# Per-parity completion semaphores for the residual gathers, first-half gathers and output stores of the fused mixture-of-experts tail

A Trainium2 kernel in raw Bass, reviewed for correctness before it was run.

## The reference

~~~python
import math
import jax, jax.numpy as jnp
from jax import lax
import numpy as np
D_MODEL = 1024
BATCH = 1
SEQ = 4096
DEPTH = 1
DEC_BATCH = 8
DEC_SEQ = 16
PAST_LEN = 1024
CHUNK = 64
SSD_WIDTH = D_MODEL // 2
SSD_HEAD_DIM = 64
SSD_HEADS = SSD_WIDTH // SSD_HEAD_DIM
SSD_GROUPS = 2
SSD_HEADS_PER_GROUP = SSD_HEADS // SSD_GROUPS
SSD_STATE = 128
CONV_WIDTH = 4
CONV_DIM = SSD_WIDTH + 2 * SSD_GROUPS * SSD_STATE
GMLP_WIDTH = D_MODEL - SSD_WIDTH
GMLP_GROUPS = 8
GMLP_GROUP_DIM = GMLP_WIDTH // GMLP_GROUPS
GMLP_CHUNK = 128
IN_PROJ = SSD_WIDTH + CONV_DIM + SSD_HEADS + 2 * GMLP_WIDTH
N_EXPERT_GROUPS = 4
EXPERTS_PER_GROUP = 8
N_EXPERTS = N_EXPERT_GROUPS * EXPERTS_PER_GROUP
TOP_K_IN_GROUP = 2
D_EXPERT = 256
MOE_BLOCK = 128
EPS = 1e-6
kernel_name = "hybrid_ssd_gmlp_hmoe_stream_step"
def rms_norm(x, g):
    xf = x.astype(jnp.float32)
    y = xf * lax.rsqrt(jnp.mean(xf * xf, axis=-1, keepdims=True) + EPS)
    return (y * g.astype(jnp.float32)).astype(x.dtype)
def layer_norm(x, g, b):
    xf = x.astype(jnp.float32)
    mu = jnp.mean(xf, axis=-1, keepdims=True)
    var = jnp.mean(jnp.square(xf - mu), axis=-1, keepdims=True)
    y = (xf - mu) * lax.rsqrt(var + EPS) * g.astype(jnp.float32) + b.astype(jnp.float32)
    return y.astype(x.dtype)
def causal_conv(xbc, prev, w, b):
    l = xbc.shape[1]
    xpad = jnp.concatenate([prev.astype(xbc.dtype), xbc], axis=1)
    out = b.astype(xbc.dtype) + sum(xpad[:, k:k + l] * w[k].astype(xbc.dtype) for k in range(CONV_WIDTH))
    return jax.nn.silu(out), xpad[:, -(CONV_WIDTH - 1):]
def ssd_scan(x, dt, a, bmat, cmat, h0, chunk):
    bsz, l = x.shape[:2]
    nc = l // chunk
    G, R, P, N = SSD_GROUPS, SSD_HEADS_PER_GROUP, SSD_HEAD_DIM, SSD_STATE
    f32 = jnp.float32
    xr = x.reshape(bsz, nc, chunk, G, R, P).astype(f32)
    dtr = dt.reshape(bsz, nc, chunk, G, R).astype(f32)
    bm = bmat.reshape(bsz, nc, chunk, G, N).astype(f32)
    cm = cmat.reshape(bsz, nc, chunk, G, N).astype(f32)
    a_dt = jnp.moveaxis(dtr * a.reshape(G, R).astype(f32), 2, -1)
    a_cs = jnp.cumsum(a_dt, axis=-1)
    xdt = xr * dtr[..., None]
    mask = jnp.tril(jnp.ones((chunk, chunk), dtype=bool))
    seg = a_cs[..., :, None] - a_cs[..., None, :]
    decay = jnp.where(mask, jnp.exp(jnp.where(mask, seg, 0.0)), 0.0)
    cb = jnp.einsum("bclgn,bcsgn->bcgls", cm, bm)
    y_diag = jnp.einsum("bcgls,bcgrls,bcsgrp->bclgrp", cb, decay, xdt)
    decay_to_end = jnp.exp(a_cs[..., -1:] - a_cs)
    chunk_states = jnp.einsum("bcsgn,bcgrs,bcsgrp->bcgrpn", bm, decay_to_end, xdt)
    chunk_decay = jnp.exp(a_cs[..., -1])
    def step(h, inp):
        st, dec = inp
        return h * dec[..., None, None] + st, h
    h_final, h_prev = lax.scan(step, h0.astype(f32),
                               (jnp.moveaxis(chunk_states, 1, 0), jnp.moveaxis(chunk_decay, 1, 0)))
    h_prev = jnp.moveaxis(h_prev, 0, 1)
    y_off = jnp.einsum("bclgn,bcgrpn,bcgrl->bclgrp", cm, h_prev, jnp.exp(a_cs))
    y = (y_diag + y_off).reshape(bsz, l, SSD_HEADS, P)
    return y, h_final
def hier_moe(h, w_rg, b_rg, w_re, b_re, w_gate, w_up, w_down):
    T = h.shape[0]
    f32 = jnp.float32
    hf = h.astype(f32)
    g_logits = hf @ w_rg.astype(f32) + b_rg.astype(f32)
    g_prob = jax.nn.softmax(g_logits, axis=-1)
    g_sel = jnp.argmax(g_logits, axis=-1)
    p_group = jnp.take_along_axis(g_prob, g_sel[:, None], axis=1)
    e_logits = (hf @ w_re.astype(f32) + b_re.astype(f32)).reshape(T, N_EXPERT_GROUPS, EXPERTS_PER_GROUP)
    e_sel_logits = jnp.take_along_axis(e_logits, g_sel[:, None, None], axis=1)[:, 0]
    top_val, top_idx = lax.top_k(e_sel_logits, TOP_K_IN_GROUP)
    weights = p_group * jax.nn.softmax(top_val, axis=-1)
    expert_idx = (g_sel[:, None] * EXPERTS_PER_GROUP + top_idx).astype(jnp.int32)
    S = T * TOP_K_IN_GROUP
    flat_e = expert_idx.reshape(S)
    flat_w = weights.reshape(S)
    order = jnp.argsort(flat_e)
    sorted_e = flat_e[order]
    counts = jnp.bincount(flat_e, length=N_EXPERTS)
    padded = (counts + MOE_BLOCK - 1) // MOE_BLOCK * MOE_BLOCK
    start = jnp.cumsum(counts) - counts
    pend = jnp.cumsum(padded)
    pstart = pend - padded
    dest = pstart[sorted_e] + jnp.arange(S, dtype=jnp.int32) - start[sorted_e]
    n_blocks = (S + MOE_BLOCK - 1) // MOE_BLOCK + N_EXPERTS
    n_slots = n_blocks * MOE_BLOCK
    slot_tok = jnp.full((n_slots,), T, jnp.int32).at[dest].set((order // TOP_K_IN_GROUP).astype(jnp.int32))
    slot_w = jnp.zeros((n_slots,), f32).at[dest].set(flat_w[order])
    block_e = jnp.minimum(jnp.searchsorted(pend, jnp.arange(n_blocks) * MOE_BLOCK, side="right"), N_EXPERTS - 1)
    h_pad = jnp.concatenate([h, jnp.zeros((1, h.shape[1]), h.dtype)], axis=0)
    def run_block(args):
        toks, e = args
        xb = h_pad[toks]
        return (jax.nn.silu(xb @ w_gate[e]) * (xb @ w_up[e])) @ w_down[e]
    ys = lax.map(run_block, (slot_tok.reshape(n_blocks, MOE_BLOCK), block_e))
    ys = ys.reshape(n_slots, -1) * slot_w[:, None].astype(ys.dtype)
    out = jnp.zeros((T + 1, ys.shape[1]), ys.dtype).at[slot_tok].add(ys)[:T]
    return out.astype(h.dtype)
def layer_forward(x, conv_prev, ssm_prev, norm1_g, w_in, conv_w, conv_b, dt_bias, a_log, d_skip,
                  ssm_norm_g, ln_v_g, ln_v_b, w_spatial, b_spatial, w_out, norm2_g,
                  w_rg, b_rg, w_re, b_re, w_gate, w_up, w_down):
    bsz, l = x.shape[:2]
    h = rms_norm(x, norm1_g)
    proj = h @ w_in.astype(h.dtype)
    z, xbc, dt_raw, gu, gv = jnp.split(
        proj, [SSD_WIDTH, SSD_WIDTH + CONV_DIM, SSD_WIDTH + CONV_DIM + SSD_HEADS,
               SSD_WIDTH + CONV_DIM + SSD_HEADS + GMLP_WIDTH], axis=-1)
    xbc_act, conv_new = causal_conv(xbc, conv_prev, conv_w, conv_b)
    xs, bm, cm = jnp.split(xbc_act, [SSD_WIDTH, SSD_WIDTH + SSD_GROUPS * SSD_STATE], axis=-1)
    dt = jax.nn.softplus(dt_raw.astype(jnp.float32) + dt_bias.astype(jnp.float32))
    a = -jnp.exp(a_log.astype(jnp.float32))
    h0 = ssm_prev.reshape(bsz, SSD_GROUPS, SSD_HEADS_PER_GROUP, SSD_HEAD_DIM, SSD_STATE)
    xh = xs.reshape(bsz, l, SSD_HEADS, SSD_HEAD_DIM)
    y, h_final = ssd_scan(xh, dt, a, bm.reshape(bsz, l, SSD_GROUPS, SSD_STATE),
                          cm.reshape(bsz, l, SSD_GROUPS, SSD_STATE), h0, min(CHUNK, l))
    y = y + xh.astype(jnp.float32) * d_skip.astype(jnp.float32)[:, None]
    gated = (y.reshape(bsz, l, SSD_WIDTH) * jax.nn.silu(z.astype(jnp.float32)))
    gated = gated.reshape(bsz, l, SSD_GROUPS, SSD_WIDTH // SSD_GROUPS)
    gated = gated * lax.rsqrt(jnp.mean(gated * gated, axis=-1, keepdims=True) + EPS)
    ssd_out = (gated.reshape(bsz, l, SSD_WIDTH) * ssm_norm_g.astype(jnp.float32)).astype(x.dtype)
    gu = jax.nn.gelu(gu)
    gv = layer_norm(jax.nn.gelu(gv), ln_v_g, ln_v_b)
    span = min(GMLP_CHUNK, l)
    nc = l // span
    w_s = jnp.tril(w_spatial[:, :span, :span]).astype(gv.dtype)
    v = gv.reshape(bsz, nc, span, GMLP_GROUPS, GMLP_GROUP_DIM)
    mixed = jnp.einsum("hts,bcshd->bcthd", w_s, v) + b_spatial[:, :span].T.astype(gv.dtype)[None, None, :, :, None]
    gmlp_out = (gu * mixed.reshape(bsz, l, GMLP_WIDTH)).astype(x.dtype)
    x = x + jnp.concatenate([ssd_out, gmlp_out], axis=-1) @ w_out.astype(x.dtype)
    h2 = rms_norm(x, norm2_g).reshape(bsz * l, D_MODEL)
    x = x + hier_moe(h2, w_rg, b_rg, w_re, b_re, w_gate, w_up, w_down).reshape(bsz, l, D_MODEL)
    ssm_new = h_final.reshape(bsz, SSD_HEADS, SSD_HEAD_DIM, SSD_STATE)
    return x, conv_new, ssm_new, gv
def setup_inputs(seed: int = 0) -> dict:
    key = jax.random.key(seed)
    ks = jax.random.split(key, 32)
    f32 = jnp.float32
    def nrm(k, shape, scale):
        return jax.random.normal(k, shape, f32) * scale
    dt0 = jnp.exp(jax.random.uniform(ks[6], (DEPTH, SSD_HEADS), f32, math.log(1e-3), math.log(1e-1)))
    return {
        "x_prompt": nrm(ks[0], (BATCH, SEQ, D_MODEL), 1.0),
        "x_sample": nrm(ks[1], (DEC_BATCH, DEC_SEQ, D_MODEL), 1.0),
        "cache_conv": nrm(ks[2], (DEPTH, DEC_BATCH, CONV_WIDTH - 1, CONV_DIM), 1.0),
        "state_ssm": nrm(ks[3], (DEPTH, DEC_BATCH, SSD_HEADS, SSD_HEAD_DIM, SSD_STATE), 0.5),
        "norm1_g": 1.0 + nrm(ks[4], (DEPTH, D_MODEL), 0.05),
        "w_in": nrm(ks[5], (DEPTH, D_MODEL, IN_PROJ), D_MODEL ** -0.5),
        "conv_w": nrm(ks[7], (DEPTH, CONV_WIDTH, CONV_DIM), CONV_WIDTH ** -0.5),
        "conv_b": nrm(ks[8], (DEPTH, CONV_DIM), 0.02),
        "dt_bias": dt0 + jnp.log(-jnp.expm1(-dt0)),
        "a_log": jnp.log(jax.random.uniform(ks[9], (DEPTH, SSD_HEADS), f32, 1.0, 16.0)),
        "d_skip": 1.0 + nrm(ks[10], (DEPTH, SSD_HEADS), 0.1),
        "ssm_norm_g": 1.0 + nrm(ks[11], (DEPTH, SSD_WIDTH), 0.05),
        "ln_v_g": 1.0 + nrm(ks[12], (DEPTH, GMLP_WIDTH), 0.05),
        "ln_v_b": nrm(ks[13], (DEPTH, GMLP_WIDTH), 0.02),
        "w_spatial": nrm(ks[14], (DEPTH, GMLP_GROUPS, GMLP_CHUNK, GMLP_CHUNK), GMLP_CHUNK ** -0.5),
        "b_spatial": 1.0 + nrm(ks[15], (DEPTH, GMLP_GROUPS, GMLP_CHUNK), 0.1),
        "w_out": nrm(ks[16], (DEPTH, D_MODEL, D_MODEL), D_MODEL ** -0.5),
        "norm2_g": 1.0 + nrm(ks[17], (DEPTH, D_MODEL), 0.05),
        "w_router_group": nrm(ks[18], (DEPTH, D_MODEL, N_EXPERT_GROUPS), D_MODEL ** -0.5),
        "b_router_group": nrm(ks[19], (DEPTH, N_EXPERT_GROUPS), 0.01),
        "w_router_expert": nrm(ks[20], (DEPTH, D_MODEL, N_EXPERTS), D_MODEL ** -0.5),
        "b_router_expert": nrm(ks[21], (DEPTH, N_EXPERTS), 0.01),
        "w_gate": nrm(ks[22], (DEPTH, N_EXPERTS, D_MODEL, D_EXPERT), D_MODEL ** -0.5),
        "w_up": nrm(ks[23], (DEPTH, N_EXPERTS, D_MODEL, D_EXPERT), D_MODEL ** -0.5),
        "w_down": nrm(ks[24], (DEPTH, N_EXPERTS, D_EXPERT, D_MODEL), D_EXPERT ** -0.5),
        "final_norm_g": 1.0 + nrm(ks[25], (D_MODEL,), 0.05),
    }
def reference(x_prompt, x_sample, cache_conv, state_ssm, norm1_g, w_in, conv_w, conv_b, dt_bias, a_log,
              d_skip, ssm_norm_g, ln_v_g, ln_v_b, w_spatial, b_spatial, w_out, norm2_g,
              w_router_group, b_router_group, w_router_expert, b_router_expert,
              w_gate, w_up, w_down, final_norm_g):
    yp, ys = x_prompt, x_sample
    conv_p, ssm_p, conv_s, ssm_s, v_s = [], [], [], [], []
    for i in range(DEPTH):
        lw = (norm1_g[i], w_in[i], conv_w[i], conv_b[i], dt_bias[i], a_log[i], d_skip[i], ssm_norm_g[i],
              ln_v_g[i], ln_v_b[i], w_spatial[i], b_spatial[i], w_out[i], norm2_g[i],
              w_router_group[i], b_router_group[i], w_router_expert[i], b_router_expert[i],
              w_gate[i], w_up[i], w_down[i])
        conv0 = jnp.zeros((yp.shape[0], CONV_WIDTH - 1, CONV_DIM), yp.dtype)
        ssm0 = jnp.zeros((yp.shape[0], SSD_HEADS, SSD_HEAD_DIM, SSD_STATE), jnp.float32)
        yp, cp, hp, _ = layer_forward(yp, conv0, ssm0, *lw)
        ys, cs, hs, vs = layer_forward(ys, cache_conv[i], state_ssm[i], *lw)
        conv_p.append(cp)
        ssm_p.append(hp)
        conv_s.append(cs)
        ssm_s.append(hs)
        v_s.append(vs)
    y_prompt = rms_norm(yp, final_norm_g)
    y_sample = rms_norm(ys, final_norm_g)
    conv_prompt = jnp.stack(conv_p)
    ssm_prompt = jnp.stack(ssm_p)
    conv_sample = jnp.stack(conv_s)
    ssm_sample = jnp.stack(ssm_s)
    gmlp_v_sample = jnp.stack(v_s)
    return (y_prompt, y_sample, conv_prompt, ssm_prompt, conv_sample, ssm_sample, gmlp_v_sample)
_drawn_inputs = setup_inputs
def setup_inputs(seed=0):
    import zlib
    import numpy as np
    out = dict(_drawn_inputs(seed))
    spreads = {}
    factors = {'ln_v_b': 2.873, 'b_router_group': 5.424, 'b_router_expert': 6.399}
    for name, (base, spread) in spreads.items():
        noise = np.random.default_rng([zlib.crc32(name.encode()), seed]).standard_normal(out[name].shape)
        drawn = base * np.exp(spread * noise) if base else spread * noise
        out[name] = __import__('jax').numpy.asarray(drawn.astype(out[name].dtype))
    for name, factor in factors.items():
        out[name] = (out[name] * factor).astype(out[name].dtype)
    return out
~~~

## The kernel before

This version failed with a semaphore race:

~~~text
SemaphoreRace: Pool (I-21895) increments semaphore 245:x2_back from 16 to 32 and is not ordered after DVE (I-19314)'s wait for it >= 16, which can be met by Pool (I-21872) (incremented it to 16) and also by this update: on hardware the wait may pass after either.
~~~

Parts that the change does not touch are left out, as marked.

~~~python
from contextlib import ExitStack
import concourse.bass as bass
from concourse import mybir
F32 = mybir.dt.float32
I32 = mybir.dt.int32
U32 = mybir.dt.uint32
ALU = mybir.AluOpType
ACT = mybir.ActivationFunctionType
AX = mybir.AxisListType
P = 128
D = 1024
KD = D // P
SEQ = 4096
NP = SEQ // P
NT = NP + 1
T = NT * P
SB, SL = 8, 16
H, HD = 8, 64
G, N = 2, 128
W = H * HD
CD = W + 2 * G * N
CB = CD // P
CW = 4
INP = W + CD + H + 2 * W
COL_Z, COL_X, COL_DT, COL_GU, COL_GV = 0, W, W + CD, W + CD + H, W + CD + H + W
NG, EG = 4, 8
NE = NG * EG
DE = 256
NR = NG + NE
R_G1, R_CBIAS, R_CW = 0, KD, KD + CB
R_BSP = R_CW + CW * CB
R_SG = R_BSP + H
R_BSS = R_SG + W // P
NROW = R_BSS + H
N_ROWS = 6
N_CONST = 3 + 2 + 3 + 2 + 1
W_GROUPS = ((COL_X, 512), (COL_X + 512, 512 + H), (COL_GU, 512), (COL_GV, 512), (COL_Z, 512))
NINIT = NE * T // P // 8
NBLK = 2 * T // P + NE
EPS = 1e-6
ARTANH = (2.000000007681758, 0.6666632164140268, 0.40024595229739224, 0.27965157758356346, 0.28157778304302755)
BIG = 1e30
class Steps:
    def __init__(self, eng, sem, fence=lambda n, k: None):
        self.eng, self.sem, self.base, self.n, self.fence = eng, sem, 0, 0, fence
    def inc(self, ins):
        self.n += 1
        ins.then_inc(self.sem, 1)
    def wait(self):
        self.eng.wait_ge(self.sem, self.base + self.n)
        self.fence(self.base, 0)
    def link(self, ins):
# ... lines 53 to 58 left out
    def loop_end(self, turns):
        assert self.n == self.per_turn, (self.n, self.per_turn)
        self.base, self.n = self.before + turns * self.per_turn, 0
def after(eng, sem, n):
    if isinstance(n, int) and n <= 0:
        return
    eng.wait_ge(sem, n)
LATER = 8192
DVE_TURN, POOL_TURN = 104, 32
GB = 4
WSLOTS = 4
def build(nc, x_prompt, x_sample, cache_conv, state_ssm, norm1_g, w_in, conv_w, conv_b, dt_bias, a_log,
          d_skip, ssm_norm_g, ln_v_g, ln_v_b, w_spatial, b_spatial, w_out, norm2_g,
          w_rg, b_rg, w_re, b_re, w_gate, w_up, w_down, final_norm_g,
          y_prompt, y_sample, conv_prompt, ssm_prompt, conv_sample, ssm_sample, gmlp_v_sample):
    ctx = ExitStack()
    with ctx:
        def sb(name, shape, dt=F32):
            return ctx.enter_context(nc.sbuf_tensor(name, shape, dt))
        def ps(name, shape):
            return ctx.enter_context(nc.psum_tensor(name, shape, F32))
        def sem(name):
            return ctx.enter_context(nc.semaphore(name))
        x2_d = nc.dram_tensor("x2_rows", [T, D], F32).ap()
        h2_d = nc.dram_tensor("h2_rows", [T + P, D], F32).ap()
        first_d = nc.dram_tensor("first_rows", [T, D], F32).ap()
        slot_d = nc.dram_tensor("slot_tokens", [NE * T + P, 2], F32).ap()
        W_IN = KD * INP
        ARENA = W_IN + KD * D
# ... lines 88 to 106 left out
        aneg_b = sb("aneg_b", [P, H])
        rb_b = sb("rb_b", [P, NR])
        wr_sb = sb("wr_sb", [P, KD, NR])
        wsT = sb("wsT", [P, H, P])
        slot_init = sb("slot_init", [P, NINIT, 2])
        cols = sb("cols", [P, NROW])
        x_in = [sb(f"x_in{u}", [P, D]) for u in range(2)]
        x_res = [sb(f"x_res{u}", [P, D]) for u in range(2)]
        hT = [sb(f"hT{u}", [P, KD, P]) for u in range(2)]
        xbc = sb("xbc", [P, CD])
        xT = sb("xT", [P, CB, P + CW - 1])
        xc = sb("xc", [P, CB, P])
        xtok = sb("xtok", [P, W])
        btok = sb("btok", [P, G * N])
        gu = [sb("gu", [P, W])] * 2
        zz = [sb("zz", [P, W])] * 2
        gv = sb("gv", [P, W])
        dec = sb("dec", [P, H, P])
        cbm = sb("cbm", [P, G, P])
        xdt = sb("xdt", [P, W])
        xw = sb("xw", [P, W])
        state = sb("state", [P, W])
        yb = sb("yb", [P, W])
        tmp = sb("tmp", [P, W])
        ycat = sb("ycat", [P, D])
        tT = sb("tT", [P, KD, P])
        h2 = sb("h2", [P, D])
        rows = h2[0:NROW, 0:P]
        iota_i = ycat[:, 0:NR + 1].bitcast(I32)
        place_i = ycat[:, 64:64 + NINIT].bitcast(I32)
        slots32 = ycat[:, 0:NE].bitcast(I32)
        dt_t = sb("dt_t", [P, H])
        adt = sb("adt", [P, H])
        dtw = sb("dtw", [P, 8, H])
        e_in = sb("e_in", [P, 3 * H])
        e_out = sb("e_out", [P, 3 * H])
        bn6 = sb("bn6", [P, 6])
        mv = sb("mv", [P, 2])
        sq = sb("sq", [P, 4])
        rs = sb("rs", [P, 8])
        lgs = sb("lgs", [P, NR])
        rt = sb("rt", [P, 16])
        gex = sb("gex", [P, NG + 1])
        gexo = sb("gexo", [P, NG + 1])
        eqt = sb("eqt", [P, NE])
        em = sb("em", [P, NE])
        oh = sb("oh", [P, 3, NE])
        rk = sb("rk", [P, NE])
        carry = sb("carry", [P, NE])
        slots = sb("slots", [P, 6], I32)
        slots_f = slots[:, :].bitcast(F32)
        spare = sb("spare", [P, 4])
        tab = sb("tab", [P, 4, P], I32)
        misc = sb("misc", [P, 2], I32)
        tcol = sb("tcol", [P, 4])
        tok0 = sb("tok0", [P, 1])
        row_i = sb("row_i", [P, 1], I32)
        tok_i = sb("tok_i", [P, P], I32)
        wt = sb("wt", [P, P])
        hb2 = [gv[:, 0:DE], gv[:, DE:2 * DE]]
        PB = [ps(f"PB{u}", [P, 512]) for u in range(2)]
        TB = [ps(f"TB{u}", [P, 4, P]) for u in range(2)]
        SS = ps("SS", [P, 2, 512])
        YB = ps("YB", [P, 512])
        MB = ps("MB", [P, 512])
        dt_p, acs_p, tot_p = MB[:, 0:H], MB[:, H:2 * H], MB[:, 2 * H:3 * H]
        cb_p = MB[:, 32:32 + G * P]
        lg_p, rk_p, cnt_p = MB[:, 288:288 + NR], MB[:, 324:324 + NE], MB[:, 356:356 + NE]
        sd_p = MB[:, 400:400 + 4 * SB]
        smp_bank = [SS[:, 0, :], SS[:, 1, :], YB[:, :]]
        names = """consts w_scaled eout_a cols_full cols_out ws_full ws_out
            xsq_ready xr_ready x_scaled xT_full xT_out
            proj0 proj1 proj_gv proj_gu proj_z xbc0_out xbc1_out gv_out gu_out z_out
            xbcT_full xbcT_out halo_saved conv_done zs_ready xc_ready cb_done xb_full xb_out
            dt_done dt_read lg_read cb_read rank_read dtneg_ready dtexp_ready dtrec_ready dt_ready trid_ready acs_done bcast_done
            ein_ready eout_ready seg_done decay_ready dec_ready xw_ready
            mixed_done bn_ready vr_ready v_ready ycat_hi
            ydiag_done yoff_done states_done state_ready gated_ready ysq_ready yr_ready ycat_ready
            ycT_full ycT_out out0 out1 x2_half x2sq_ready x2r_ready h2_ready
            h2T_full h2T_out logits_done gexin_ready gexout_ready pick_ready rank_done slots_ready
            smp_zero smp_cache_T smp_cache_out smp_ws_T smp_ws_out smp_st_T smp_st_out smp_masks smp_dec_full
            smp_dec_out smp_new stateT_full stateT_out
            tab_cols tab_rows rows_ready lists_T lists_out tables gx_T gx_out0 gx_out1 gu_full silu_out hb_ready hbT_full hbT_out
            dn_full dn_out0 dn_out1 idx_out x2_added first_added fin_mean fin_sq fin_r fin_out all_stored""".split()
        s = {n: sem(n) for n in names}
        x_loaded = [sem(f"x_loaded{u}") for u in range(2)]
        res_loaded = [sem(f"res_loaded{u}") for u in range(2)]
        win_loaded = [sem(f"win_loaded{k}") for k in range(len(W_GROUPS))]
        rows_loaded, const_loaded, wout_loaded = sem("rows_loaded"), sem("const_loaded"), sem("wout_loaded")
        lists_set, scattered = sem("lists_set"), sem("scattered")
        x2_stored, h2_stored = sem("x2_stored"), sem("h2_stored")
        convp_stored, convs_stored, ssm_stored = (sem(n) for n in ("convp_stored", "convs_stored", "ssm_stored"))
        smp_loaded = sem("smp_loaded")
        w_loaded, wd_loaded = sem("w_loaded"), sem("wd_loaded")
        lists_loaded = sem("lists_loaded")
        gathered = [sem(f"gathered{n}") for n in range(GB)]
        first_kept, first_back, x2_back, y_stored = (sem(n) for n in ("first_kept", "first_back", "x2_back", "y_stored"))
        gf_loaded, slots_set = (sem(n) for n in ("gf_loaded", "slots_set"))
        dve_step, pool_step = sem("dve_step"), sem("pool_step")
        x_tiles = x_prompt.rearrange("a (t p) d -> (a t) p d", p=P)
        y_tiles = y_prompt.rearrange("a (t p) d -> (a t) p d", p=P)
        x2_tiles = x2_d.rearrange("(t p) d -> t p d", p=P)
        h2_tiles = h2_d.rearrange("(t p) d -> t p d", p=P)
        def at_tile(tiles, t):
            if isinstance(t, int):
                return tiles[t, :, :]
            return tiles[bass.ds(t, 1), :, :].rearrange("a p d -> (a p) d")
        def input_tile(t):
            if isinstance(t, int) and t == NP:
                return x_sample.rearrange("b l d -> (b l) d")
            return at_tile(x_tiles, t)
        used = [0]
        def flat_of(ap):
            return ap.rearrange("p a b -> p (a b)")
        def take(n):
            used[0] += n
            assert used[0] <= ARENA, used[0]
            return arena[:, used[0] - n:used[0]]
        CMW = SB * (P + SL)
        st_old = take(SB * W).rearrange("p (q b n) -> p q b n", q=SB, b=4)
        st_T = take(SB * W).rearrange("p (q w) -> p q w", q=SB)
        cmask = take(G * CMW).rearrange("p (g w) -> p g w", g=G)
        bmask = take(G * SB * N).rearrange("p (g q n) -> p g q n", g=G, q=SB)
        wsT_s = take(H * P).rearrange("p (h t) -> p h t", h=H)
        ws_nat = take(H * P).rearrange("p (h t) -> p h t", h=H)
        xT_s = take(CB * SB * (SL + CW - 1)).rearrange("p (b q l) -> p b q l", b=CB, q=SB)
        cache_sb = take(CD)
        adt_e = take(W)
        st_dec = take(4 * SB)
        sample_end = used[0]
        used[0] = 0
        WSLOT = KD * 2 * DE + 2 * D
        SLOT_AT = [(k + WSLOTS - 1) % WSLOTS * WSLOT for k in range(WSLOTS)]
        SLOT = [arena[:, a:a + WSLOT] for a in SLOT_AT]
        assert sample_end <= SLOT_AT[0], sample_end
        used[0] = WSLOTS * WSLOT
        gf_b = take(D)
        f_buf = [take(D) for _ in range(2)]
        m_buf = [take(D), xbc[:, :]]
        xr_buf = [flat_of(xT[:, :, :])[:, 0:D], g2_b[:, :]]
        def half(b):
            return slice(4 * b, 4 * b + 4)
        def flat(ap):
            return ap.rearrange("p a b -> p (a b)")
        class Turn:
            def __init__(self, j, u):
                self.j, self.u = j, u
                self.i = 2 * j + u
                n = self.i if isinstance(self.i, int) else None
                self.first, self.sample, self.end = n == 0, n == NP, n == NT
                self.prev = not self.first
                self.next, self.next2, self.next3 = (n is None or n + k <= NP for k in (1, 2, 3))
        def over_tiles(eng, turn, steps=None, per_turn=0):
            turn(Turn(0, 0))
            turn(Turn(0, 1))
            last = NP // 2 - 2
            if steps:
                steps.loop_begin(per_turn)
            with eng.Fori(1, last) as j:
                if steps:
                    steps.loop_at(j - 1)
                turn(Turn(j, 0))
                turn(Turn(j, 1))
            if steps:
                steps.loop_end(last - 1)
            for i in range(2 * last, NT + 1):
                turn(Turn(i // 2, i % 2))
        def transpose8(pe, src, waits, done):
            for b in range(2):
                for sm, n in waits(b):
                    after(pe, s[sm], n)
                for k in range(4):
                    mm = nc.tensor.transpose(TB[b][:, k, :], src(4 * b + k), ident[:])
                mm.then_inc(s[done], 1)
        def block_of(t):
            return lambda c: t[:, c * P:(c + 1) * P]
        def project(pe, u, out, col, n, done, waits):
            for sm, v in waits:
                pe.wait_ge(s[sm], v)
            for k in range(KD):
                mm = nc.tensor.matmul(out, hT[u][:, k, :], w_in_sb[:, k, col:col + n], start=k == 0, stop=k == KD - 1)
            mm.then_inc(s[done], 1)
        def pe_turn(pe, tn):
            i, j, u = tn.i, tn.j, tn.u
            v = 1 - u
            if tn.end:
                pe_end(pe, tn)
                return
            if tn.sample:
                pe_sample_setup(pe)
            before = (lambda b: [("xT_out", 3 + b)]) if tn.first else \
                (lambda b: [("smp_st_out", SB - 1 + b)]) if tn.sample else (lambda b: [("ycT_out", 2 * i - 1 + b)])
            transpose8(pe, block_of(xbc), lambda b: [(f"xbc{b}_out", i + 1)] + before(b), "xbcT_full")
# ... lines 300 to 405 left out
        def pe_sample_setup(pe):
            pe.wait_ge(smp_loaded, 16 * (SB + 2))
            pe.wait_ge(s["state_ready"], NP + 1)
            R = SB * (CW - 1)
# ... lines 410 to 563 left out
        def act_sample_setup(act):
            R = SB * (CW - 1)
# ... lines 566 to 602 left out
        V = nc.vector
# ... lines 604 to 1012 left out
        TAB_SLOT, TAB_NTH, TAB_EXPERT, TAB_PEND = 0, 1, 2, 3
# ... lines 1014 to 1018 left out
        y_buf = [x_res[0][:, :], x_res[1][:, :], flat(tT[:, :, :]), flat(wsT[:, :, :])]
        first_i, last_i, smp_i = (lng_b[:, k * P:(k + 1) * P].bitcast(I32) for k in range(3))
        SURE = 2 * T // P // 2
        PAIRS = NBLK // 2
# ... lines 1023 to 1026 left out
        def over_pairs(eng, step):
            used = pairs_used(eng)
            for j in range(PAIRS):
                if j < SURE:
                    step(2 * j)
                    step(2 * j + 1)
                else:
                    with eng.If(j < used):
                        step(2 * j)
                        step(2 * j + 1)
            return used
        def dve_tables(dve, st):
            nb, some, pend, pstart, nth = (eqt[:, :], em[:, :], oh[:, 0, :], oh[:, 1, :], oh[:, 2, :])
# ... lines 1040 to 1050 left out
            st.inc(V.tensor_tensor(pstart, pend, nb, ALU.subtract))
            st.link(V.memset(some[:, 0:1], 1.0))
            st.link(V.tensor_scalar(ebase, ebase, float(NE - 1), float(-NE), ALU.min, ALU.add))
            oe = lgs[:, 0:NE]
            st.link(V.tensor_scalar(oe, iota_e[:, :], ebase, None, ALU.is_equal))
            st.link(V.tensor_tensor(oe, oe, pstart, ALU.mult))
            st.link(V.tensor_reduce(start, oe, AX.X, ALU.add))
            st.link(V.tensor_tensor(place, tok0[:, :], start, ALU.subtract))
            st.link(V.tensor_scalar(place, place, float(T // P), float(NE * T // P), ALU.min, ALU.add))
            V.scalar_tensor_tensor(out=row_i[:, :], in0=ebase, scalar=float(T // P), in1=place, op0=ALU.mult,
                                   op1=ALU.add).then_inc(s["rows_ready"], 1)
            st.inc(V.tensor_tensor_scan(out=nth, data0=ones[:, 0:NE], data1=some, initial=0.0, op0=ALU.mult, op1=ALU.add))
            st.link(V.tensor_tensor(cmp, cmp, some, ALU.mult))
            st.inc(V.tensor_reduce(kth, cmp, AX.X, ALU.add))
            st.link(V.tensor_scalar(last, nth[:, NE - 1:NE], -1.0, None, ALU.add))
            st.link(V.tensor_tensor(kth, kth, last, ALU.min))
            st.inc(V.tensor_scalar(tcol[:, 1:2], kth, 1.0, None, ALU.add))
            st.link(V.tensor_scalar(ni[:, 0:1], kth, float(WSLOTS - 1), None, ALU.add))
            st.link(V.tensor_scalar(ni[:, 0:1], ni[:, 0:1], WSLOTS - 1, None, ALU.bitwise_and))
            st.inc(V.tensor_scalar(tcol[:, 0:1], ni[:, 0:1], float(WSLOT), None, ALU.mult))
            st.link(V.tensor_scalar(cmp, nth, tok0[:, :], None, ALU.is_le))
            st.inc(V.tensor_reduce(start, cmp, AX.X, ALU.add))
            st.link(V.tensor_scalar(last, tok0[:, :], 1.0, None, ALU.add))
            st.inc(V.tensor_scalar(tcol[:, 2:3], start, float(NE - 1), None, ALU.min))
            st.link(V.tensor_scalar(cmp, nth, last, None, ALU.is_le))
            st.link(V.tensor_tensor(cmp, cmp, pend, ALU.mult))
            st.link(V.tensor_reduce(start, cmp, AX.X, ALU.max))
            V.tensor_scalar(tcol[:, 3:4], start, 1.0, None, ALU.add).then_inc(s["tab_cols"], 1)
            st.inc(V.tensor_copy(misc[:, 1:2], nth[:, NE - 1:NE]))
            st.link(V.tensor_scalar(misc[:, 0:1], pend[:, NE - 1:NE], 1.0, None, ALU.add))
            st.link(V.tensor_scalar(misc[:, 0:1], misc[:, 0:1], 1, None, ALU.logical_shift_right))
            dve.wait_ge(s["tab_rows"], 1)
            V.tensor_copy(tab[0:1, :, :], MB[0:1, :].rearrange("p (a b) -> p a b", a=4)).then_inc(s["tables"], 1)
            dve.wait_ge(s["lists_T"], 1)
            st.link(V.tensor_copy(first_i, PB[1][:, 0:P]))
            V.tensor_scalar(tok_i[:, :], first_i, LATER - 1, None, ALU.bitwise_and).then_inc(s["lists_out"], 1)
            V.tensor_copy(wt[:, :], PB[1][:, P:2 * P]).then_inc(s["lists_out"], 1)
            early, last_f = lnb_b[:, 0:P], lnb_b[:, P:2 * P]
            st.link(V.tensor_copy(last_f, first_i))
            st.link(V.tensor_scalar(early, last_f, float(LATER), 2.0 * LATER, ALU.is_lt, ALU.mult))
            st.link(V.scalar_tensor_tensor(out=last_f, in0=last_f, scalar=float(-LATER), in1=early, op0=ALU.add, op1=ALU.add))
            st.inc(V.tensor_copy(last_i, last_f))
            st.link(V.tensor_scalar(early, last_f, float(SEQ), 2.0 * LATER, ALU.is_lt, ALU.mult))
            st.link(V.scalar_tensor_tensor(out=last_f, in0=last_f, scalar=float(-SEQ), in1=early, op0=ALU.add, op1=ALU.add))
            V.tensor_copy(smp_i, last_f).then_inc(s["idx_out"], 1)
        def sp_phase2(sp):
            def of(x, e):
                return x[0, e, :, :] if isinstance(e, int) else x[0, bass.ds(e, 1), :, :].rearrange("a k n -> (a k) n")
            def load_gate_up(e, slot):
                gup = SLOT[slot][:, 0:KD * 2 * DE].rearrange("p (k n) -> p k n", k=KD)
                sp.dma_start(gup[:, :, 0:DE], of(w_gate, e).rearrange("(k p) n -> p k n", p=P)).then_inc(w_loaded, 16)
                sp.dma_start(gup[:, :, DE:], of(w_up, e).rearrange("(k p) n -> p k n", p=P)).then_inc(w_loaded, 16)
            def load_down(e, slot):
                dn = SLOT[slot][:, KD * 2 * DE:].rearrange("p (k n) -> p k n", k=2)
                sp.dma_start(dn, of(w_down, e).rearrange("(k p) n -> p k n", p=P)).then_inc(w_loaded, 16)
            sp.wait_ge(s["x2_half"], 2 * NT)
            sp.dma_start(gf_b, final_norm_g.rearrange("(a n) -> a n", a=1).broadcast_to([P, D])).then_inc(gf_loaded, 16)
            load_gate_up(0, 0)
            load_down(0, 0)
            store_states(sp)
            sp.wait_ge(s["tables"], 1)
            sp.wait_ge(ssm_stored, 32)
            experts = sp.value_load(misc[0:1, 1:2], min_val=1, max_val=NE)
            for k in range(1, NE):
                with sp.If(k < experts):
                    expert = entry(sp, TAB_EXPERT, k, 0, NE - 1)
                    sp.wait_ge(w_loaded, 48 * k)
                    if k >= WSLOTS:
                        before = entry(sp, TAB_PEND, k - WSLOTS, 1, NBLK + 1)
                        sp.wait_ge(s["gu_full"], before)
                        load_gate_up(expert, k % WSLOTS)
                        sp.wait_ge(s["dn_full"], before)
                        load_down(expert, k % WSLOTS)
                    else:
                        load_gate_up(expert, k)
                        load_down(expert, k)
        def pool_phase2(pool):
            pool.wait_ge(s["rows_ready"], 1)
            pool.wait_ge(scattered, 32 * NT)
            nc.gpsimd.indirect_dma_start(out=list_rows, out_offset=None, in_=slot_d.rearrange("(r n) a -> r (n a)", n=P),
                                         in_offset=bass.IndirectOffsetOnAxis(ap=row_i[:, 0:1], axis=0)).then_inc(lists_loaded, 16)
            pool.wait_ge(s["lists_out"], 2)
            pool.wait_ge(s["tables"], 1)
            pool.wait_ge(h2_stored, 16 * (NT + 1))
            def rows_of(dram, out, index, b, done, last=T - 1):
                nc.gpsimd.indirect_dma_start(out=out, out_offset=None, in_=dram, bounds_check=last, oob_is_err=False,
                                             in_offset=bass.IndirectOffsetOnAxis(ap=index[:, b:b + 1], axis=0)).then_inc(done, 16)
            def rows_to(dram, src, index, b, done, last=T - 1):
                nc.gpsimd.indirect_dma_start(out=dram, in_=src, in_offset=None, bounds_check=last, oob_is_err=False,
                                             out_offset=bass.IndirectOffsetOnAxis(ap=index[:, b:b + 1], axis=0)).then_inc(done, 16)
            def gather(b):
                n = b % GB
                after(pool, s["gx_T"], 2 * (b - GB + 1))
                rows_of(h2_d[:, :], g_buf[n], tok_i, b, gathered[n], T + P - 1)
            def residual(b):
                after(pool, s["x2_added"], b - 1)
                rows_of(x2_d[:, :], xr_buf[b % 2], last_i, b, x2_back)
            def earlier(b):
                after(pool, first_kept, 16 * b)
                after(pool, s["fin_sq"], b - 1)
                rows_of(first_d[:, :], m_buf[b % 2], last_i, b, first_back)
            def step(b):
                for k in range(2):
                    pool.wait_ge(s[f"dn_out{k}"], b + 1)
                rows_to(first_d[:, :], y_buf[b % GB], first_i, b, first_kept)
                gather(b + 3)
                residual(b + 1)
                pool.wait_ge(s["fin_sq"], b + 1)
                r = rs[:, b % 2:b % 2 + 1]
                nc.gpsimd.tensor_scalar(r, sq[:, b % 2:b % 2 + 1], 1.0 / D, EPS, ALU.mult, ALU.add).then_inc(s["fin_mean"], 1)
                pool.wait_ge(s["fin_mean"], b + 1)
                nc.gpsimd.tensor_tensor(r, r, neg_half[:, 0:1], ALU.pow).then_inc(s["fin_r"], 1)
                earlier(b + 1)
                pool.wait_ge(s["fin_out"], b + 1)
                rows_to(y_prompt.rearrange("a n d -> (a n) d"), f_buf[b % 2], last_i, b, y_stored, SEQ - 1)
                rows_to(y_sample.rearrange("a n d -> (a n) d"), f_buf[b % 2], smp_i, b, y_stored, P - 1)
                if b % 2 and b // 2 >= SURE - 1:
                    pool.wait_ge(gathered[(b + 3) % GB], 16 * ((b + 3) // GB + 1))
                    pool.wait_ge(x2_back, 16 * (b + 2))
                    pool.wait_ge(first_back, 16 * (b + 2))
            for n in range(3):
                gather(n)
            pool.wait_ge(s["idx_out"], 1)
            pool.wait_ge(x2_stored, 16 * NT)
            pool.wait_ge(convs_stored, 16 * CW)
            residual(0)
            earlier(0)
            used = over_pairs(pool, step)
            pool.wait_ge(y_stored, 64 * used)
            nc.gpsimd.tensor_tensor(spare[:, 3:4], neg_half[:, 0:1], neg_half[:, 0:1], ALU.mult).then_inc(s["all_stored"], 1)
        def pe_rows(pe, b):
            pe.wait_ge(gathered[b % GB], 16 * (b // GB + 1))
            for k in range(2):
                after(pe, s[f"gx_out{k}"], b)
                for c in range(4):
                    mm = nc.tensor.transpose(TB[k][:, c, :], g_buf[b % GB][:, (4 * k + c) * P:(4 * k + c + 1) * P], ident[:])
                mm.then_inc(s["gx_T"], 1)
        def pe_gate_up(pe, b):
            u = b % 2
            slot = entry(pe, TAB_SLOT, b, 0, SLOT_AT[0])
            pe.wait_ge(w_loaded, entry(pe, TAB_NTH, b, 1, NE) * 48)
            for k in range(2):
                pe.wait_ge(s[f"gx_out{k}"], b + 1)
            after(pe, s["hb_ready"], b - 1)
            for k in range(KD):
                mm = nc.tensor.matmul(PB[u][:, :], hT[u][:, k, :], arena[:, bass.ds(slot + k * 2 * DE, 2 * DE)],
                                      start=k == 0, stop=k == KD - 1)
            mm.then_inc(s["gu_full"], 1)
        def pe_table_rows(pe):
            pe.wait_ge(s["tab_cols"], 1)
            pe.wait_ge(s["rank_read"], NT)
            for c in range(4):
                mm = nc.tensor.transpose(MB[0:1, c * P:(c + 1) * P], tcol[:, c:c + 1], ident[:])
            mm.then_inc(s["tab_rows"], 1)
            pe.wait_ge(lists_loaded, 16)
            for a in range(2):
                mm = nc.tensor.transpose(PB[1][:, a * P:(a + 1) * P], list_rows[:, a::2], ident[:])
            mm.then_inc(s["lists_T"], 1)
        def pe_phase2(pe):
            pe_table_rows(pe)
            pe.wait_ge(s["stateT_out"], 1)
            pe.wait_ge(s["tables"], 1)
            pe.wait_ge(s["h2T_out"], 2 * NT)
            pe.wait_ge(s["h2_ready"], NT)
            pe.wait_ge(s["lists_out"], 2)
            def step(b):
                u = b % 2
                pe_gate_up(pe, b + 1)
                slot = entry(pe, TAB_SLOT, b, 0, SLOT_AT[0])
                pe.wait_ge(s["hb_ready"], b + 1)
                after(pe, s["hbT_out"], b)
                for k in range(2):
                    mm = nc.tensor.transpose(YBv[:, k, :], hb2[u][:, k * P:(k + 1) * P], ident[:])
                mm.then_inc(s["hbT_full"], 1)
                pe_rows(pe, b + 2)
                pe.wait_ge(s["hbT_out"], b + 1)
                for n in range(2):
                    after(pe, s[f"dn_out{n}"], b)
                    for k in range(2):
                        mm = nc.tensor.matmul(SS[:, n, :], hTb[:, k, :],
                                              arena[:, bass.ds(slot + KD * 2 * DE + k * D + n * 512, 512)],
                                              start=k == 0, stop=k == 1)
                mm.then_inc(s["dn_full"], 1)
            pe_rows(pe, 0)
            pe_rows(pe, 1)
            pe_gate_up(pe, 0)
            over_pairs(pe, step)
        def act_phase2(act):
            act.wait_ge(x2_stored, 16 * NT)
            act.wait_ge(s["lists_out"], 2)
            act.wait_ge(s["tables"], 1)
            def rows0(b):
                u = b % 2
                act.wait_ge(s["gx_T"], 2 * b + 1)
                after(act, s["gu_full"], b)
                nc.scalar.activation(hT[u][:, half(0), :], TB[0][:, :, :], ACT.Copy).then_inc(s["gx_out0"], 1)
            def silu(b):
                u = b % 2
                act.wait_ge(s["gu_full"], b + 2)
                after(act, s["hb_ready"], b - 1)
                nc.scalar.activation(silu_g[u], PB[u][:, 0:DE], ACT.Silu).then_inc(s["silu_out"], 1)
            def step(b):
                act.wait_ge(s["hbT_full"], b + 1)
                after(act, s["dn_full"], b + 1)
                nc.scalar.activation(hTb, YBv, ACT.Copy).then_inc(s["hbT_out"], 1)
                silu(b + 1)
                rows0(b + 2)
                act.wait_ge(s["dn_full"], b + 2)
                after(act, first_kept, 16 * (b - GB + 1))
                after(act, s["x2_added"], b - GB + 1)
                nc.scalar.activation(y_buf[b % GB][:, 0:512], SS[:, 0, :], ACT.Copy, scale=wt[:, b:b + 1]).then_inc(s["dn_out0"], 1)
                act.wait_ge(s["first_added"], b + 1)
                nc.scalar.activation(m_buf[b % 2], f_buf[b % 2], ACT.Square, accum_out=sq[:, b % 2:b % 2 + 1]).then_inc(s["fin_sq"], 1)
            rows0(0)
            rows0(1)
            silu(0)
            over_pairs(act, step)
        def dve_phase2(dve, st):
            def rows1(b):
                u = b % 2
                dve.wait_ge(s["gx_T"], 2 * b + 2)
                after(dve, s["gu_full"], b)
                V.tensor_copy(hT[u][:, half(1), :], TB[1][:, :, :]).then_inc(s["gx_out1"], 1)
            def gate(b):
                u = b % 2
                dve.wait_ge(s["silu_out"], b + 1)
                after(dve, s["hbT_full"], b - 1)
                V.tensor_tensor(hb2[u], silu_g[u], PB[u][:, DE:], ALU.mult).then_inc(s["hb_ready"], 1)
            def step(b):
                gate(b + 1)
                rows1(b + 2)
                dve.wait_ge(s["dn_full"], b + 2)
                after(dve, first_kept, 16 * (b - GB + 1))
                V.tensor_scalar(y_buf[b % GB][:, 512:], SS[:, 1, :], wt[:, b:b + 1], None, ALU.mult).then_inc(s["dn_out1"], 1)
                f = f_buf[b % 2]
                for k in range(2):
                    dve.wait_ge(s[f"dn_out{k}"], b + 1)
                dve.wait_ge(x2_back, 16 * (b + 1))
                after(dve, y_stored, 32 * (b - 1))
                V.tensor_tensor(f, y_buf[b % GB], xr_buf[b % 2], ALU.add).then_inc(s["x2_added"], 1)
                dve.wait_ge(s["x2_added"], b + 1)
                dve.wait_ge(first_back, 16 * (b + 1))
                V.tensor_tensor(f, f, m_buf[b % 2], ALU.add).then_inc(s["first_added"], 1)
                dve.wait_ge(s["fin_r"], b + 1)
                V.scalar_tensor_tensor(out=f, in0=f, scalar=rs[:, b % 2:b % 2 + 1], in1=gf_b, op0=ALU.mult,
                                       op1=ALU.mult).then_inc(s["fin_out"], 1)
            dve.wait_ge(x2_stored, 16 * NT)
            dve.wait_ge(convs_stored, 16 * CW)
            dve.wait_ge(s["tables"], 1)
            rows1(0)
            rows1(1)
            gate(0)
            dve.wait_ge(gf_loaded, 16)
            over_pairs(dve, step)
        def sp_end(sp):
            sp.wait_ge(s["all_stored"], 1)
            for sm, n in ((convp_stored, 1), (convs_stored, CW), (ssm_stored, 2), (x2_stored, NT), (h2_stored, NT + 1)):
                sp.wait_ge(sm, 16 * n)
        block = ctx.enter_context(nc.Block())
        @block.tensor
        def _(pe):
            pe_phase1(pe)
            pe_phase2(pe)
        @block.scalar
        def _(act):
            act_phase1(act)
            act_phase2(act)
        @block.vector
        def _(dve):
            st = dve_phase1(dve)
            dve_tables(dve, st)
            dve_phase2(dve, st)
        @block.gpsimd
        def _(pool):
            pool_phase1(pool)
            pool_phase2(pool)
        @block.sync
        def _(sp):
            sp_phase1(sp)
            sp_phase2(sp)
            sp_end(sp)
_INS = ["x_prompt", "x_sample", "cache_conv", "state_ssm", "norm1_g", "w_in", "conv_w", "conv_b", "dt_bias", "a_log",
        "d_skip", "ssm_norm_g", "ln_v_g", "ln_v_b", "w_spatial", "b_spatial", "w_out", "norm2_g",
        "w_router_group", "b_router_group", "w_router_expert", "b_router_expert", "w_gate", "w_up", "w_down",
        "final_norm_g"]
_OUTS = [(1, SEQ, D), (SB, SL, D), (1, 1, CW - 1, CD), (1, 1, H, HD, N), (1, SB, CW - 1, CD), (1, SB, H, HD, N),
         (1, SB, SL, W)]
def kernel(**inputs):
    import numpy as _np
    import concourse.bacc as _bacc
    from concourse.bass_utils import run_bass_kernel_spmd as _run
    nc = _bacc.Bacc("TRN2", target_bir_lowering=False, num_devices=1)
    arrays, args = {}, []
    for name in _INS:
        a = _np.ascontiguousarray(inputs[name])
        arrays[f"in_{name}"] = a
        args.append(nc.dram_tensor(f"in_{name}", a.shape, mybir.dt.from_np(a.dtype), kind="ExternalInput").ap())
    for i, shape in enumerate(_OUTS):
        args.append(nc.dram_tensor(f"out_{i}", shape, F32, kind="ExternalOutput").ap())
    build(nc, *args)
    r = _run(nc, [arrays], core_ids=[0])
    return tuple(r.results[0][f"out_{i}"] for i in range(len(_OUTS)))
~~~

## The change

The expert phase double-buffers its residual rows, its earlier expert results and its finished rows, but counted all DMAs of one kind on a single semaphore, while two DMAs of the residual rows or of the finished rows could be in flight. The change gives `x2_back`, `first_back` and `y_stored` one semaphore per buffer and recomputes every wait as a count of that parity's DMAs. The gather of earlier results for block 0 is dropped, because no token can meet its second expert in the first block. Waits on the earlier results therefore start at block 1.

~~~diff
--- before.py
+++ after.py
@@ -199,9 +199,10 @@
         smp_loaded = sem("smp_loaded")
         w_loaded, wd_loaded = sem("w_loaded"), sem("wd_loaded")
         lists_loaded = sem("lists_loaded")
         gathered = [sem(f"gathered{n}") for n in range(GB)]
-        first_kept, first_back, x2_back, y_stored = (sem(n) for n in ("first_kept", "first_back", "x2_back", "y_stored"))
+        first_kept = sem("first_kept")
+        first_back, x2_back, y_stored = ([sem(f"{n}{u}") for u in range(2)] for n in ("first_back", "x2_back", "y_stored"))
         gf_loaded, slots_set = (sem(n) for n in ("gf_loaded", "slots_set"))
         dve_step, pool_step = sem("dve_step"), sem("pool_step")
         x_tiles = x_prompt.rearrange("a (t p) d -> (a t) p d", p=P)
         y_tiles = y_prompt.rearrange("a (t p) d -> (a t) p d", p=P)
@@ -1143,13 +1144,13 @@
                 after(pool, s["gx_T"], 2 * (b - GB + 1))
                 rows_of(h2_d[:, :], g_buf[n], tok_i, b, gathered[n], T + P - 1)
             def residual(b):
                 after(pool, s["x2_added"], b - 1)
-                rows_of(x2_d[:, :], xr_buf[b % 2], last_i, b, x2_back)
+                rows_of(x2_d[:, :], xr_buf[b % 2], last_i, b, x2_back[b % 2])
             def earlier(b):
                 after(pool, first_kept, 16 * b)
                 after(pool, s["fin_sq"], b - 1)
-                rows_of(first_d[:, :], m_buf[b % 2], last_i, b, first_back)
+                rows_of(first_d[:, :], m_buf[b % 2], last_i, b, first_back[b % 2])
             def step(b):
                 for k in range(2):
                     pool.wait_ge(s[f"dn_out{k}"], b + 1)
                 rows_to(first_d[:, :], y_buf[b % GB], first_i, b, first_kept)
@@ -1161,23 +1162,23 @@
                 pool.wait_ge(s["fin_mean"], b + 1)
                 nc.gpsimd.tensor_tensor(r, r, neg_half[:, 0:1], ALU.pow).then_inc(s["fin_r"], 1)
                 earlier(b + 1)
                 pool.wait_ge(s["fin_out"], b + 1)
-                rows_to(y_prompt.rearrange("a n d -> (a n) d"), f_buf[b % 2], last_i, b, y_stored, SEQ - 1)
-                rows_to(y_sample.rearrange("a n d -> (a n) d"), f_buf[b % 2], smp_i, b, y_stored, P - 1)
+                rows_to(y_prompt.rearrange("a n d -> (a n) d"), f_buf[b % 2], last_i, b, y_stored[b % 2], SEQ - 1)
+                rows_to(y_sample.rearrange("a n d -> (a n) d"), f_buf[b % 2], smp_i, b, y_stored[b % 2], P - 1)
                 if b % 2 and b // 2 >= SURE - 1:
                     pool.wait_ge(gathered[(b + 3) % GB], 16 * ((b + 3) // GB + 1))
-                    pool.wait_ge(x2_back, 16 * (b + 2))
-                    pool.wait_ge(first_back, 16 * (b + 2))
+                    pool.wait_ge(x2_back[0], 16 * ((b + 1) // 2 + 1))
+                    pool.wait_ge(first_back[0], 16 * ((b + 1) // 2))
             for n in range(3):
                 gather(n)
             pool.wait_ge(s["idx_out"], 1)
             pool.wait_ge(x2_stored, 16 * NT)
             pool.wait_ge(convs_stored, 16 * CW)
             residual(0)
-            earlier(0)
             used = over_pairs(pool, step)
-            pool.wait_ge(y_stored, 64 * used)
+            for u in range(2):
+                pool.wait_ge(y_stored[u], 32 * used)
             nc.gpsimd.tensor_tensor(spare[:, 3:4], neg_half[:, 0:1], neg_half[:, 0:1], ALU.mult).then_inc(s["all_stored"], 1)
         def pe_rows(pe, b):
             pe.wait_ge(gathered[b % GB], 16 * (b // GB + 1))
             for k in range(2):
@@ -1284,13 +1285,13 @@
                 V.tensor_scalar(y_buf[b % GB][:, 512:], SS[:, 1, :], wt[:, b:b + 1], None, ALU.mult).then_inc(s["dn_out1"], 1)
                 f = f_buf[b % 2]
                 for k in range(2):
                     dve.wait_ge(s[f"dn_out{k}"], b + 1)
-                dve.wait_ge(x2_back, 16 * (b + 1))
-                after(dve, y_stored, 32 * (b - 1))
+                dve.wait_ge(x2_back[b % 2], 16 * (b // 2 + 1))
+                after(dve, y_stored[b % 2], 32 * (b // 2))
                 V.tensor_tensor(f, y_buf[b % GB], xr_buf[b % 2], ALU.add).then_inc(s["x2_added"], 1)
                 dve.wait_ge(s["x2_added"], b + 1)
-                dve.wait_ge(first_back, 16 * (b + 1))
+                after(dve, first_back[b % 2], 16 * ((b + 1) // 2))
                 V.tensor_tensor(f, f, m_buf[b % 2], ALU.add).then_inc(s["first_added"], 1)
                 dve.wait_ge(s["fin_r"], b + 1)
                 V.scalar_tensor_tensor(out=f, in0=f, scalar=rs[:, b % 2:b % 2 + 1], in1=gf_b, op0=ALU.mult,
                                        op1=ALU.mult).then_inc(s["fin_out"], 1)
~~~

## The check

The check is the build for the chip, then a run in the instruction-level simulator with its race detector on. The run must end, and the outputs must be finite and agree with the reference within bounds. The ways it can end:

A. it passes
B. a data race: two accesses to the same memory (SBUF, PSUM or DRAM) that nothing orders, a PSUM bank conflict among them
C. a semaphore race: a wait that different increments can meet, or an increment or clear that is not ordered with a wait and can change what the wait sees
D. deadlock or hang: instructions wait on each other for ever, whether the build finds the cycle, the simulator stops, or the run times out
E. NaN or inf turns up in an output or on the way
F. wrong values: finite, but they differ from the reference by more than the check allows
G. a read of memory that was never written or still holds another tile's data, or an access out of bounds
H. the build refuses the kernel: no space, an operand or instruction that the hardware rules do not allow, or a check of the builder such as low-precision accumulation
I. the chip stops the program with an error

## The review, before the run

**Residual gathers.** `residual(b)` adds 16 to `x2_back[b % 2]`, and DVE waits for `16 * (b // 2 + 1)`: 16, 16, 32, 32 for b = 0 to 3. `after(pool, s["x2_added"], b - 1)` places gather b after step b-2 has passed its wait. The reported race is therefore closed. The pool's tail wait at odd b covers gather b+1 on index 0, with count `(b + 1) // 2 + 1`. Correct.

**First-half gathers.** They are now issued only for b ≥ 1. Index 1 serves 1, 3, 5 and index 0 serves 2, 4, 6. `16 * ((b + 1) // 2)` gives 0, 16, 16, 32, 32, which is exact. Reuse of `m_buf` is held by `fin_sq`. Pool's tail wait is also exact.

**Stores.** Each step adds 32 to its parity. DVE waits for `32 * (b // 2)`, which is every earlier store from that `f_buf`. New stores follow `fin_out`, hence follow that wait. The final `32 * used` is right, since `used` counts pairs.

**`first_kept`.** It stays one semaphore, but `earlier(b + 1)` waits for `16 * (b + 1)` before the next `rows_to`, so its updates form a chain. Safe.

**DRAM.** `earlier(b)` may still be reading `first_d` when `rows_to` writes block b. The rows differ, because one block holds one expert's distinct tokens. Token rows reach y once each.

**Deadlock.** Step b needs `residual(b)` and `earlier(b)`, both issued by pool one step before. Block 0 needs no `earlier`. No cycle found.

**Semaphore space.** The old `x2_back` was number 245. Five more followed it, up to 250 if numbering is contiguous, and three are added, reaching about 253 of 256. This is tight, but it should fit unless the block structure claims several more.

**Block 0 with `earlier(0)` gone.** DVE still adds `m_buf[0]`. It lies at arena columns 27648 to 28672, inside the old output weights if those follow `W_IN` = 20544. That gives finite stale values. All `last_i` of block 0 are out of range, so those rows are never stored. The old gather would have skipped them too.

**Least trusted: rows whose `last_i` is out of range.** `bounds_check=last, oob_is_err=False` should leave those rows of `xr_buf` and `m_buf` unchanged. But `m_buf[b % 2]` is also the destination of ACT's `ACT.Square` of `f_buf[b % 2]`. Two blocks later, a row that is still not "last" therefore computes f = y + xr + f_old², with the same stale xr. Nothing clears it.

Take an element near 4, which is common among 1024 columns of x2. The values run 4, 20, 404, 1.6e5, 2.7e10, 7e20, and the next square exceeds 3.4e38. Five or six same-parity blocks without a gather suffice, about a dozen blocks in all.

Such runs must occur. With about 264 slots per expert there are two or three blocks each. Expert 0 of a group has only first visits, expert 1 about 6/7, expert 2 about 5/7, expert 3 about 4/7, and padding rows are never last. Roughly a tenth of the row chains last long enough, over 128 rows, two parities and four groups.

The Square and its `accum_out` then become inf. `pow` gives 0, and the next visit of that row forms inf × 0 = NaN in `scalar_tensor_tensor`. Stored rows are clean, since a "last" row gets fresh xr and m. The outputs alone would pass, but non-finite values do appear on the way. The earlier version failed in block 0, so this recurrence has not been exercised yet.

The verdict turns on whether the simulator rejects non-finite intermediate results.

Chances: A 32%, B 6%, C 7%, D 2%, E 41%, F 3%, G 3%, H 5%, I 1%.

Forecast: E

## The result

The version produced NaN or inf.

~~~text
NonfiniteError: dt.float32@arena_set+25600:[[28736, 128], [1, 1024]]_acted has 1 nonfinite elements, 0.000762939453125%
~~~

## The repair

A later version passed the same check. Against the failing version:

~~~diff
--- before.py
+++ after.py
@@ -194,26 +194,27 @@
         win_loaded = [sem(f"win_loaded{k}") for k in range(len(W_GROUPS))]
         rows_loaded, const_loaded, wout_loaded = sem("rows_loaded"), sem("const_loaded"), sem("wout_loaded")
         lists_set, scattered = sem("lists_set"), sem("scattered")
         x2_stored, h2_stored = sem("x2_stored"), sem("h2_stored")
         convp_stored, convs_stored, ssm_stored = (sem(n) for n in ("convp_stored", "convs_stored", "ssm_stored"))
         smp_loaded = sem("smp_loaded")
         w_loaded, wd_loaded = sem("w_loaded"), sem("wd_loaded")
         lists_loaded = sem("lists_loaded")
         gathered = [sem(f"gathered{n}") for n in range(GB)]
-        first_kept = sem("first_kept")
+        first_set, first_kept = sem("first_set"), sem("first_kept")
         first_back, x2_back, y_stored = ([sem(f"{n}{u}") for u in range(2)] for n in ("first_back", "x2_back", "y_stored"))
         gf_loaded, slots_set = (sem(n) for n in ("gf_loaded", "slots_set"))
         dve_step, pool_step = sem("dve_step"), sem("pool_step")
         x_tiles = x_prompt.rearrange("a (t p) d -> (a t) p d", p=P)
         y_tiles = y_prompt.rearrange("a (t p) d -> (a t) p d", p=P)
         x2_tiles = x2_d.rearrange("(t p) d -> t p d", p=P)
         h2_tiles = h2_d.rearrange("(t p) d -> t p d", p=P)
+        first_tiles = first_d.rearrange("(t p) d -> t p d", p=P)
         def at_tile(tiles, t):
             if isinstance(t, int):
                 return tiles[t, :, :]
             return tiles[bass.ds(t, 1), :, :].rearrange("a p d -> (a p) d")
         def input_tile(t):
             if isinstance(t, int) and t == NP:
                 return x_sample.rearrange("b l d -> (b l) d")
             return at_tile(x_tiles, t)
         used = [0]
@@ -940,18 +941,19 @@
             i, j, u = tn.i, tn.j, tn.u
             v = 1 - u
             if tn.next3:
                 sp.wait_ge(s["xT_full"], 2 * (i + 2))
                 sp.dma_start(x_in[v][:, :], input_tile(i + 3)).then_inc(x_loaded[v], 16)
             if tn.prev:
                 sp.wait_ge(s["h2_ready"], i)
                 sp.dma_start(at_tile(x2_tiles, i - 1), x_res[v][:, :]).then_inc(x2_stored, 16)
                 sp.dma_start(at_tile(h2_tiles, i - 1), h2[:, :]).then_inc(h2_stored, 16)
+                sp.dma_start(at_tile(first_tiles, i - 1), g2_b[:, :]).then_inc(first_set, 16)
             if tn.end:
                 sp.dma_start(at_tile(h2_tiles, NT), h2[:, :]).then_inc(h2_stored, 16)
             if tn.next:
                 after(sp, x2_stored, 16 * i)
                 sp.dma_start(x_res[v][:, :], input_tile(i + 1)).then_inc(res_loaded[v], 16)
             if isinstance(i, int) and i == NP - 1:
                 sp.wait_ge(s["xbc1_out"], NP)
                 sp.dma_start(conv_prompt[0, 0, :, :], xbc[P - CW + 1:, :]).then_inc(convp_stored, 16)
                 sp.wait_ge(s["dt_done"], NT)
@@ -1168,18 +1170,19 @@
                 if b % 2 and b // 2 >= SURE - 1:
                     pool.wait_ge(gathered[(b + 3) % GB], 16 * ((b + 3) // GB + 1))
                     pool.wait_ge(x2_back[0], 16 * ((b + 1) // 2 + 1))
                     pool.wait_ge(first_back[0], 16 * ((b + 1) // 2))
             for n in range(3):
                 gather(n)
             pool.wait_ge(s["idx_out"], 1)
             pool.wait_ge(x2_stored, 16 * NT)
             pool.wait_ge(convs_stored, 16 * CW)
+            pool.wait_ge(first_set, 16 * NT)
             residual(0)
             used = over_pairs(pool, step)
             for u in range(2):
                 pool.wait_ge(y_stored[u], 32 * used)
             nc.gpsimd.tensor_tensor(spare[:, 3:4], neg_half[:, 0:1], neg_half[:, 0:1], ALU.mult).then_inc(s["all_stored"], 1)
         def pe_rows(pe, b):
             pe.wait_ge(gathered[b % GB], 16 * (b // GB + 1))
             for k in range(2):
                 after(pe, s[f"gx_out{k}"], b)
@@ -1255,19 +1258,19 @@
                 after(act, s["dn_full"], b + 1)
                 nc.scalar.activation(hTb, YBv, ACT.Copy).then_inc(s["hbT_out"], 1)
                 silu(b + 1)
                 rows0(b + 2)
                 act.wait_ge(s["dn_full"], b + 2)
                 after(act, first_kept, 16 * (b - GB + 1))
                 after(act, s["x2_added"], b - GB + 1)
                 nc.scalar.activation(y_buf[b % GB][:, 0:512], SS[:, 0, :], ACT.Copy, scale=wt[:, b:b + 1]).then_inc(s["dn_out0"], 1)
                 act.wait_ge(s["first_added"], b + 1)
-                nc.scalar.activation(m_buf[b % 2], f_buf[b % 2], ACT.Square, accum_out=sq[:, b % 2:b % 2 + 1]).then_inc(s["fin_sq"], 1)
+                nc.scalar.activation(h2[:, :], f_buf[b % 2], ACT.Square, accum_out=sq[:, b % 2:b % 2 + 1]).then_inc(s["fin_sq"], 1)
             rows0(0)
             rows0(1)
             silu(0)
             over_pairs(act, step)
         def dve_phase2(dve, st):
             def rows1(b):
                 u = b % 2
                 dve.wait_ge(s["gx_T"], 2 * b + 2)
                 after(dve, s["gu_full"], b)
~~~

## Which parts matter

Each of these was run through the same check:

- only the part of the repair at lines 203 to 203 (from `first_kept = sem("first_kept")`) of the failing version: produced NaN or inf, as before
- only the part of the repair at lines 211 to 211 (from `def at_tile(tiles, t):`) of the failing version: produced NaN or inf, as before
- only the part of the repair at lines 1264 to 1264 (from `nc.scalar.activation(m_buf[b % 2], f_buf[b % 2], ACT.Square, accum_out`) of the failing version: passed the check

## Why

The tool names the tile. `W_IN` is 8 × 2568 = 20544 and `KD * D` is 8192, so an arena row is 28736 columns, the pitch in the message. Four slots of `WSLOT` = 6144 end at 24576, `gf_b` takes 24576 to 25600, and `f_buf[0]` starts at 25600. `m_buf[0]` is 27648 to 28672. The value called `_acted` is therefore most likely the result of ACT's Square of `f_buf[0]`. One element of 131072 is non-finite, which matches the percentage printed.

Two lines close a loop through one buffer. ACT runs `nc.scalar.activation(m_buf[b % 2], f_buf[b % 2], ACT.Square, ...)`, and wants only the `accum_out`. It dumps the squares into the buffer that `earlier` fills by gather. DVE later runs `V.tensor_tensor(f, f, m_buf[b % 2], ALU.add)`.

`earlier` gathers with `last_i`, `bounds_check=last, oob_is_err=False`. A row that is a first visit or padding has `last_i` out of range, and the gather leaves it as it was. If the block two later skips that row too, `m_buf` still holds the square there, so f becomes y + stale residual + f_old².

The squares are taken before normalisation, so nothing damps them. Starting near 4, f runs about 4, 20, 404, 1.6e5, 2.7e10, 7e20. The square of the last exceeds the fp32 maximum of 3.4e38. About six blocks of one parity with no gather into that row are enough. One lone element is what a first overflow looks like.

The change under review did not write this line. The earlier version stopped on a semaphore race in block 0: a wait for 16 is `16 * (b + 1)` at b = 0. It never got far enough. Dropping `earlier(0)` is not shown to be needed for the fault, since all of block 0's `last_i` are out of range.

The repair that matters sends the Square to `h2[:, :]`. Run alone, this line passed the check. It is a cure: in the expert phase as printed, `m_buf` is then written only by gathers, so a skipped row keeps a bounded old value and the sum cannot compound. `h2` is free by then: the first Square depends on gathers that follow the pool's wait on `h2_stored`.

The rest of the repair fills `first_d` from `g2_b` and makes the pool wait on `first_set`. It is not needed for this check. Its declarations, the `first_set` semaphore and `first_tiles`, were each run alone and failed as before, but alone they do nothing. The stores and the wait were not run without the Square line; by the code they cannot stop the squares feeding back.

The evidence does not settle which block or element overflowed. It also does not show the growth step by step. That skipped rows stay unchanged is supported by the run of the one line: had they been overwritten, the destination of the squares would not have mattered.

## On a chip

By the code the fault would probably not corrupt outputs on a chip: a stored row has in-range `last_i`, so its `xr_buf` and `m_buf` rows are fresh, its `sq` is recomputed, and rows holding inf are skipped by the output scatters. If skipped rows keep their contents there too, the overflow itself would also occur, in discarded rows. This rests on reading the code; nothing shown was run on a chip.

## The review in hindsight

The review found the fault and chose the right letter. The deciding step was to ask what the rows hold that a gather skips: "`m_buf[b % 2]` is also the destination of ACT's `ACT.Square` of `f_buf[b % 2]`". It then worked out f = y + xr + f_old² and carried the numbers to overflow in the Square, which is the instruction result the tool most likely names.

It also placed `m_buf[0]` at columns 27648 to 28672. That same layout puts `f_buf[0]` at 25600, the offset in the message.

It saw that the recurrence had not been exercised before, because the earlier version failed in block 0.

Its doubt, with A at 32%, was whether non-finite intermediate results count. The check as described settles this only loosely: it asks for finite outputs, while case E also covers values "on the way". The further step to inf × 0 = NaN in `scalar_tensor_tensor` was most likely not reached in the run, since a Square seems to have stopped it first. No real flaw in the argument.

## What to carry to other kernels

When a gather skips out-of-range rows, ask what those rows hold and who wrote it last; "never stored" does not mean "never computed with". Do not use a buffer that a masked load fills as the throwaway destination of an operation kept only for its accumulator: if a later trip adds that buffer, the discarded values feed back. Once a synchronisation fault is repaired, trace many trips rather than the first, because the earlier failure may have hidden anything that needs several blocks to grow.
